# A change to a kernel

A Trainium2 kernel in Tile. Each change is traced through the code before it is run; then its result is given, and at the end why.

## The inputs

From the reference program:

~~~python
D_MODEL = 1024
BATCH = 1
SEQ = 128
DEPTH = 1
DEC_BATCH = 1
DEC_SEQ = 256
PAST_LEN = 128
GRID_W = 64
MIX_WIDTH = D_MODEL
MLSTM_WIDTH = MIX_WIDTH // 2
MLSTM_HEADS = 4
MLSTM_HEAD_DIM = MLSTM_WIDTH // MLSTM_HEADS
FOURIER_WIDTH = MIX_WIDTH - MLSTM_WIDTH
FOURIER_GROUPS = 4
FOURIER_GROUP_DIM = FOURIER_WIDTH // FOURIER_GROUPS
N_GATES = 4 * MLSTM_HEADS
Q_OFF = 0
K_OFF = MLSTM_WIDTH
V_OFF = 2 * MLSTM_WIDTH
O_OFF = 3 * MLSTM_WIDTH
G_OFF = 4 * MLSTM_WIDTH
F_OFF = G_OFF + N_GATES
IN_COLS = F_OFF + FOURIER_WIDTH
CHUNK = 128
N_EXPERTS = 32
TOP_K = 4
D_FF = D_MODEL
SWIGLU_LIMIT = 7.0
SWIGLU_ALPHA = 1.702
MOE_BLOCK = 128
DEEPNORM_ALPHA = (2 * DEPTH) ** 0.25
DEEPNORM_BETA = (8 * DEPTH) ** -0.25
LN_EPS = 1e-5
kernel_name = "hymba_mlstm_fnet_moe_deepnorm_diffusion_step"
F32 = jnp.float32
_drawn_inputs = setup_inputs
def setup_inputs(seed: int = 0) -> dict:
    key = jax.random.key(seed)
    ks = jax.random.split(key, 24)
    nrm = lambda k, s: jax.random.normal(k, s, F32)
    H, DH = MLSTM_HEADS, MLSTM_HEAD_DIM
    gate_bias = jnp.concatenate([
        0.1 * nrm(ks[0], (DEPTH, H)),
        3.0 + 0.5 * nrm(ks[1], (DEPTH, H)),
        0.1 * nrm(ks[2], (DEPTH, H)),
        3.0 + 0.5 * nrm(ks[3], (DEPTH, H)),
    ], axis=-1)
    return {
        "x_prompt": nrm(ks[4], (BATCH, SEQ, D_MODEL)),
        "x_sample": nrm(ks[5], (DEC_BATCH, DEC_SEQ, D_MODEL)),
        "state_C": 0.1 * nrm(ks[6], (DEC_BATCH, DEPTH, 2, H, DH, DH)),
        "state_n": 0.1 * nrm(ks[7], (DEC_BATCH, DEPTH, 2, H, DH)),
        "state_m": jax.random.uniform(ks[8], (DEC_BATCH, DEPTH, 2, H), F32, 0.0, 3.0),
        "c": nrm(ks[9], (DEC_BATCH, D_MODEL)),
        "c_ctx": nrm(ks[10], (D_MODEL,)),
        "w_ada": 0.5 * D_MODEL ** -0.5 * nrm(ks[11], (DEPTH, D_MODEL, 6 * D_MODEL)),
        "b_ada": 0.02 * nrm(ks[12], (DEPTH, 6 * D_MODEL)),
        "w_in": D_MODEL ** -0.5 * nrm(ks[13], (DEPTH, D_MODEL, IN_COLS)),
        "gate_bias": gate_bias,
        "mlstm_norm_w": 1.0 + 0.02 * nrm(ks[14], (DEPTH, MLSTM_WIDTH)),
        "w_out": DEEPNORM_BETA * MIX_WIDTH ** -0.5 * nrm(ks[15], (DEPTH, MIX_WIDTH, D_MODEL)),
        "ln1_w": 1.0 + 0.02 * nrm(ks[16], (DEPTH, D_MODEL)),
        "ln1_b": 0.02 * nrm(ks[17], (DEPTH, D_MODEL)),
        "router_w": D_MODEL ** -0.5 * nrm(ks[18], (DEPTH, D_MODEL, N_EXPERTS)),
        "router_b": 0.01 * nrm(ks[19], (DEPTH, N_EXPERTS)),
        "w_gate_up": D_MODEL ** -0.5 * nrm(ks[20], (DEPTH, N_EXPERTS, D_MODEL, 2 * D_FF)),
        "b_gate_up": 0.02 * nrm(ks[21], (DEPTH, N_EXPERTS, 2 * D_FF)),
        "w_down": DEEPNORM_BETA * D_FF ** -0.5 * nrm(ks[22], (DEPTH, N_EXPERTS, D_FF, D_MODEL)),
        "b_down": 0.02 * nrm(ks[23], (DEPTH, N_EXPERTS, D_MODEL)),
        "ln2_w": 1.0 + 0.02 * nrm(jax.random.fold_in(key, 101), (DEPTH, D_MODEL)),
        "ln2_b": 0.02 * nrm(jax.random.fold_in(key, 102), (DEPTH, D_MODEL)),
    }
def setup_inputs(seed=0):
    import zlib
    import numpy as np
    out = dict(_drawn_inputs(seed))
    spreads = {}
    factors = {'state_C': 7.381,
     'state_n': 8.0,
     'state_m': 8.0,
     'mlstm_norm_w': 128.49,
     'router_b': 25.33,
     'b_gate_up': 26.873,
     'b_down': 8.0,
     'ln2_w': 20.188,
     'ln2_b': 20.681}
    for name, (base, spread) in spreads.items():
        noise = np.random.default_rng([zlib.crc32(name.encode()), seed]).standard_normal(out[name].shape)
        drawn = base * np.exp(spread * noise) if base else spread * noise
        out[name] = jnp.asarray(drawn.astype(out[name].dtype))
    for name, factor in factors.items():
        out[name] = (out[name] * factor).astype(out[name].dtype)
    return out
~~~

## The kernel

This version passes the check below. Parts that the changes do not touch are left out, as marked.

~~~python
import math
from itertools import zip_longest
from contextlib import ExitStack
import numpy as np
import concourse.bass as bass
import concourse.tile as tile
from concourse import mybir
from concourse.bass import ds
from concourse._compat import with_exitstack
FT = mybir.dt.float32
FR = mybir.dt.float32r
I32 = mybir.dt.int32
# ... lines 13 to 17 left out
D = 1024
T = 384
NB = 3
H = 4
NE = 32
# ... lines 23 to 31 left out
def make_plan():
    sizes = [[64, 64]] + [KINDS[k] for k in SEQUENCE]
    units, at = [], 0
    for z in sizes:
        units.append(list(range(at, at + len(z))))
# ... lines 37 to 43 left out
UNITS, SIZES, SIZE, RANKS = make_plan()
ORDER = list(range(NE))
# ... lines 46 to 49 left out
def tables():
# ... lines 51 to 58 left out
    c[:, C_CAP:C_CAP + NE] = SIZE
# ... lines 60 to 77 left out
def tile_layer(ctx, tc, x_prompt, x_sample, state_C, state_n, state_m, c, c_ctx, w_ada, b_ada, w_in,
               gate_bias, mlstm_norm_w, w_out, ln1_w, ln1_b, router_w, router_b, w_gu, b_gu, w_dn,
               b_dn, ln2_w, ln2_b, t_cst, t_dft, t_pos, y_prompt, y_sample, new_C, new_n, new_m,
               dbg=None):
    nc = tc.nc
    PE, DVE, ACT, POOL, SP = nc.tensor, nc.vector, nc.scalar, nc.gpsimd, nc.sync
    ctx.enter_context(tc.manual_schedule())
    ringp = ctx.enter_context(tc.tile_pool(name="ring", bufs=RING))
    keep = ctx.enter_context(tc.tile_pool(name="keep", bufs=1))
# ... lines 87 to 89 left out
    def ring(a, b):
        w = ringp.tile([128, 4096], FT, name="w")
# ... lines 92 to 103 left out
    def dump(name, ap):
        if dbg and name in dbg:
            POOL.dma_start(dbg[name], ap)
    cst = keep.tile([128, C_N], FT, name="cst")
    def iota(n, e):
        io = cst[:, C_IO:C_IO + n].rearrange("p (b e s) -> p b e s", b=1, e=1)
        return io.to_broadcast([128, NB, e, n])
# ... lines 111 to 114 left out
    tX = [keep.tile([128, D], FT, name=f"tX{b}") for b in range(NB)]
# ... lines 116 to 119 left out
    og = p1.tile([128, NB, 512], FT, name="og")
    C0 = p1a.tile([128, 8, 129], FT, name="C0")
    v1 = p1a.tile([128, NB, H, 129], FT, name="v1")
# ... lines 123 to 135 left out
    SP.dma_start(cst[:, 0:128], t_cst[:, 0:128])
    for b in (1, 2):
        SP.dma_start(tX[b], x_sample[0, (b - 1) * 128:b * 128])
    SP.dma_start(crow[0:8], c.rearrange("o (k p) -> (o k) p", p=128))
    SP.dma_start(crow[8:16], c_ctx.rearrange("(k p) -> k p", p=128))
    win, ada = {}, {}
    def load_ada(g, i):
        w = ring(2, 2048)
        SP.dma_start(w, w_ada[0, i * 256:(i + 1) * 256, g * 2048:(g + 1) * 2048].rearrange("(k p) n -> p k n", p=128))
# ... lines 145 to 148 left out
    def load_win(name, off):
        w = ring(8, 512)
        SP.dma_start(w, w_in[0, :, off:off + 512].rearrange("(k p) n -> p k n", p=128))
# ... lines 152 to 154 left out
    for i, w in enumerate(ada0):
        for a in range(2):
            SP.dma_start(w[:, :, 256 * a:256 * a + 256],
                         w_ada[0, :, 1024 * a + 256 * i:1024 * a + 256 * i + 256].rearrange("(k p) n -> p k n", p=128))
        if i == 0:
            SP.dma_start(tX[0], x_prompt[0])
            SP.dma_start(wg, w_in[0, :, 2048:2064].rearrange("(k p) n -> p k n", p=128))
        for k in {0: (0,), 1: (1,), 3: (2, 3)}.get(i, ()):
            SP.dma_start(kw_[:, 2 * k:2 * k + 2], w_in[0, 256 * k:256 * k + 256, 512:1024].rearrange("(k p) n -> p k n", p=128))
    SP.dma_start(cst[:, 128:], t_cst[:, 128:])
    gb = p1.tile([128, 1], FT, name="gb")
    m0 = p1.tile([36, 1], FT, name="m0")
    POOL.memset(m0, 0.0)
    dft = p1.tile([128, 902], FT, name="dft")
    POOL.memset(csT, 0.0)
# ... lines 170 to 183 left out
    SP.dma_start(C0[:, :, 0:128], state_C[0, 0].rearrange("d h p n -> p (d h) n"))
# ... lines 185 to 191 left out
    SP.dma_start(dft, t_dft)
    wo = []
    for i in range(2):
        w = ring(8, 512)
        SP.dma_start(w, w_out[0, :, i * 512:(i + 1) * 512].rearrange("(k p) n -> p k n", p=128))
        wo.append([w])
    wo[0].append(ring(8, 512).bitcast(FR))
    early = ring(2, 2048)
    wo[0].append(ring(8, 512).bitcast(FR))
# ... lines 201 to 208 left out
    def ahead(i):
        while todo and len(cut) <= i:
            cut.append(todo.pop(0)())
    with tc.tile_pool(name="psA", bufs=1, space=PSUM, reuse_waits="tile") as psA:
# ... lines 213 to 274 left out
        for i, (hi, lo) in enumerate(wgs):
            src = wg[:, 4 * i:4 * i + 4].rearrange("p k (q n) -> p k q n", q=4)
            wide = lambda t: t.rearrange("p k (q n) -> p k q n", q=4)[:, :, :, 0:4]
            POOL.memset(hi.bitcast(FT), 0.0)
            POOL.memset(lo.bitcast(FT), 0.0)
            POOL.tensor_copy(wide(hi), src)
            POOL.tensor_sub(wide(lo), src, wide(hi).bitcast(FT))
        for q in range(4):
            POOL.dma_start(gb[32 * q:32 * q + 4], gate_bias[0, 4 * q:4 * q + 4].unsqueeze(1))
        for d in range(2):
            POOL.dma_start(m0[32 * d:32 * d + 4], state_m[0, 0, d].unsqueeze(1))
# ... lines 286 to 296 left out
        POOL.memset(rowt, 0.0)
# ... lines 298 to 324 left out
    POOL.memset(v1[:, :, :, 128:129], 1.0)
    dbn = dram.tile([2, 6 * D], FT, name="dbn")
    with tc.tile_pool(name="psB", bufs=1, space=PSUM, reuse_waits="tile") as psB:
# ... lines 328 to 348 left out
        def proj_N(n, evac, *between):
            p = [bankB(i) for i in range(3)]
            for c_ in range(4):
                w = cut[4 * n + c_]
                for b in range(NB):
# ... lines 354 to 387 left out
        def gates_3():
            ACT.activation(R[64:100], bb, AF.Exp, scale=-1.0)
            ACT.activation(fr, MM, AF.Exp, scale=-1.0, bias=m0)
            for d in range(2):
                POOL.dma_start(new_m[0, 0, d].unsqueeze(1), bb[32 * d:32 * d + 4, 127 * (1 - d):127 * (1 - d) + 1])
# ... lines 393 to 397 left out
        def columns():
# ... lines 399 to 402 left out
            for b in range(NB):
# ... lines 404 to 416 left out
        def ada_rest(g_, i):
# ... lines 418 to 425 left out
            for cnd in range(2):
                (ACT if g_ == 1 else SP).dma_start(dbn[cnd, g_ * 2048:(g_ + 1) * 2048].rearrange("(t n) -> t n", t=4), mr[cnd:128:32])
        Wt = {}
        we = p1a.tile([128, 2, H], FT, name="we")
        def weights(h):
# ... lines 431 to 440 left out
            for d in range(2):
# ... lines 442 to 446 left out
                POOL.affine_select(E[:, lo:lo + 384], E[:, lo:lo + 384], pattern=[[0, 3], [1 - 2 * d, 128]], compare_op=OP.is_ge,
# ... lines 448 to 459 left out
        def head_mm(h):
            pN = pair("n")
            pI = pair("i")
            for d in range(2):
                for b in range(NB):
# ... lines 465 to 471 left out
        def head_out(h):
# ... lines 473 to 494 left out
            for b in range(NB):
# ... lines 496 to 498 left out
        def head_norm(h):
            hh, mv = Nm.pop(h)
            rstd(mv[:, :, 1])
            for b in range(NB):
                DVE.tensor_scalar(og[:, b, h * 128:(h + 1) * 128], hh[:, b], mv[:, b, 0:1], mv[:, b, 1:2], op0=OP.subtract, op1=OP.mult)
        def heads_T():
            pT = [pair("n")[:, 0], pair("i")[:, 0], psB.tile([128, 512], FT, name="a"), bankB(1)]
            for b in range(NB):
# ... lines 507 to 534 left out
        def state_w(d):
# ... lines 536 to 538 left out
            POOL.tensor_mul(kws_[d], kn, we[:, d].unsqueeze(2).to_broadcast([128, H, 128]))
        def state(d):
# ... lines 541 to 545 left out
            SP.dma_start(new_C[0, 0, d].rearrange("h p n -> p h n"), Cn[:, :, 0:128])
# ... lines 547 to 559 left out
        def mod_loads():
            for cnd in range(2):
                SP.dma_start(sm[32 * cnd:32 * cnd + 32, 0:4], rd(dbn[cnd, 2 * D:6 * D]))
# ... lines 563 to 580 left out
        SP.dma_start(early, w_gu[0, ORDER[0], 0:256].rearrange("(k p) n -> p k n", p=128))
# ... lines 582 to 585 left out
        head_norm(0)
        head_out(2)
        for i in range(2):
            wo_split(i, 0)
        proj_N(3, ev_o, lambda: (mod_loads(), fourier_B(0), fourier_A(2), head_norm(1), head_out(3), wo_split(2, 0), wo_split(3, 0)),
               lambda: (mod_rest(), fourier_B(1), fourier_A(3), wo_split(2, 1), wo_split(3, 1)),
               lambda: (fourier_B(2), head_norm(2), head_norm(3), fourier_B(3), wo_split(0, 1)))
        ACT.dma_start(new_n[0, 0].rearrange("d h p -> h d p"), nn.rearrange("h (d p) -> h d p", d=2))
        bc = {}
        def load_bc(cnd, *names):
            for nm_, tag in names:
                t = bc[nm_, cnd] = p2.tile([128, D], FT, name=tag)
                SP.dma_start(t, bcast(dab[{"g1": 0, "A": 2, "D": 4}[nm_], cnd:cnd + 1]))
        mH = keep.tile([128, 8, T], FR, name="mH", tag="B")
        mL = bcp.tile([128, 8, T], FR, name="mL", tag="mT")
        for gr in range(4):
            split(fo[gr], mH[:, 4 + gr], mL[:, 4 + gr])
        heads_T()
        wo_split(1, 1)
        wo[1].append(ring(8, 512).bitcast(FR))
        for i in range(4, 8):
            wo_split(i, 0)
        ACT.preload_act_table_set("natural_log_exp_and_others")
        dump("og", og)
    ph1.close()
    ringh = ctx.enter_context(tc.tile_pool(name="ringh", bufs=2, reuse_waits="tile"))
    ringq = ctx.enter_context(tc.tile_pool(name="ringq", bufs=RING2 - 1, reuse_waits="tile"))
    late = ctx.enter_context(tc.tile_pool(name="late", bufs=1, reuse_waits="tile"))
    eidi = late.tile([1, NE], I32, name="eidi")
    code = late.tile([128, NB, NE], FT, name="code")
    gate = late.tile([128, NB, NE], FT, name="gate")
    PmQ = late.tile([128, NE, 4], FR, name="PmQ")
    cnts = late.tile([32, NE], FT, name="cnts")
    key = late.tile([32, NE], FT, name="key")
    sc32 = late.tile([32, NE], FT, name="sc32")
    cl = late.tile([32, 8], FT, name="cl")
    Ms = [(late.tile([128, 3], FT, name="m2", bufs=3), late.tile([128, 2, 6], FT, name="s6", bufs=3)) for _ in range(NB)]
    m2 = [late.tile([128, 3], FT, name="m3", bufs=3) for _ in range(NB)]
    aff = late.tile([128, 2, 8], FT, name="aff")
    WT = {("g", ORDER[0], 0): [early[:, k] for k in range(2)]}
    rings = [ringh, ringq, ringp, ringp, ringp, ringq, ringp]
    def slot(a, b, whole=False, hold=False):
        pool = ringp if hold else next(p for p in rings if p is not ringh or not whole)
        rings.remove(pool)
        if not hold:
            rings.append(pool)
        n = 2 if pool is ringh else 1
        return [pool.tile([128, 4096 // n], FT, name="w").rearrange("p (a b) -> p a b", a=a // n) for _ in range(n)]
    def fill(tiles, src, parts=1):
        parts = max(parts, len(tiles))
        a = src.shape[1]
        rows = [t[:, k] for t in tiles for k in range(a // len(tiles))]
        for q in range(parts):
            t, n, lo = tiles[q * len(tiles) // parts], a // parts, q * (a // parts)
            at = lo % (a // len(tiles))
            SP.dma_start(t[:, at:at + n], src[:, lo:lo + n])
        return rows
    def which(j):
        return ds(SP.value_load(eidi[0:1, j:j + 1], min_val=0, max_val=NE - 1), 1) if j > 1 else slice(j, j + 1)
    def load_gu(j):
        ex = which(j)
        for i in range(4):
            if ("g", j, i) in WT:
                continue
            WT["g", j, i] = fill(slot(2, 2048), w_gu[0, ex, i * 256:(i + 1) * 256].rearrange("o (k p) n -> p (o k) n", p=128))
            yield
    def load_dn(j):
        ex = which(j)
        if j == ORDER[-1]:
            for i, parts in enumerate((1, 2)):
                src = w_dn[0, ex, :, i * 512:(i + 1) * 512].rearrange("o (k p) n -> p (o k) n", p=128)
                WT["d", j, i] = fill(slot(8, 512), src, parts)
            return
        for i in (1, 0) if j == ORDER[0] else (0, 1):
            src = w_dn[0, ex, i * 512:(i + 1) * 512].rearrange("o (k p) n -> p (o k) n", p=128)
            if i and j == ORDER[0]:
                w, w1 = keep.tile([128, 3, D], FT, name="w0", tag="B"), mo.tile([128, D], FT, name="y1", bufs=1)
                SP.dma_start(w, src[:, 0:3])
                SP.dma_start(w1, src[:, 3])
                WT["d", j, i] = [w[:, k] for k in range(3)] + [w1]
# ... lines 666 to 672 stand in the diff
            if on_dve:
                DVE.tensor_scalar(x, pl[:, jj], aff[:, 1, j:j + 1], aff[:, 0, j:j + 1], op0=OP.mult, op1=OP.add)
            else:
                ACT.activation(x, pl[:, jj], AF.Identity, bias=aff[:, 0, j:j + 1], scale=aff[:, 1, j:j + 1])
        DVE.tensor_add(XT, XT, pc)
    p2 = ph2.enter_context(tc.tile_pool(name="p2", bufs=1, reuse_waits="tile"))
    gu0 = load_gu(ORDER[0])
    next(gu0)
    O0 = p2.tile([128, NB, 128], FT, name="O0")
    load_bc(1, ("g1", "g1c"))
    uq0 = [p2.tile([128, 4, 128], FT, name="uq")]
    sel = p2.tile([128, 4, NE], FT, name="sel")
    csb = p2.tile([128, 4, NE], FT, name="csb")
    rwA = p2.tile([128, 2, 8, NE], FT, name="rwA")
    Dc = p2.tile([128, D], FT, name="Dc")
    tiny = [p2.tile([128, 44], FT, name="tiny", bufs=2) for _ in range(2)]
    next(gu0)
    load_bc(0, ("g1", "g1"))
    prep = p2.tile([128, D], FT, name="prep")
    rwB, rw = (prep[:, q:q + 256].rearrange("p (k e) -> p k e", k=8) for q in (0, 256))
    rb, rs, mrow = prep[:, 512:544], prep[:, 768:896].rearrange("p (i e) -> p i e", i=4), prep[:32, 896:1024]
    SP.dma_start(rw, router_w[0].rearrange("(k p) n -> p k n", p=128))
    SP.dma_start(rb, bcast(router_b))
    SP.dma_start(mrow, dab[1:3].rearrange("i c (k p) -> (i c k) p", p=128))
    bc["D", 1] = Dc
    SP.dma_start(Dc, bcast(dab[4, 1:2]))
    list(gu0)
    dx = dram.tile([128, D], FT, name="dx")
    POOL.memset(sel, 0.0)
    Pm = PmQ[:, :, 0].bitcast(FT)
    POOL.memset(PmQ.bitcast(FT), 0.0)
    tri = cst[:, C_TRI:C_TRI + 128]
    ecol = cst[:32, C_E:C_E + 1]
    with tc.tile_pool(name="psC", bufs=2, space=PSUM, reuse_waits="tile") as psC:
        pp = psC.tile([128, 4, NE], FT, name="pp", bufs=1)
        plg = psC.tile([128, 3, NE], FT, name="lg", bufs=1)
        pm0 = [psC.tile([128, 512], FT, name="pm")]
        pu0 = [psC.tile([128, 4, 128], FT, name="pu")]
        xt = [psC.tile([128, 4, 128], FT, name="xt") for _ in range(2)]
        uq = {}
        halves = (slice(0, 512), slice(512, 1024))
        Pj = {}
        def out_rows(b, i, between={}, part=None):
            if part != 1:
                Pj[b, i] = pm0.pop() if pm0 else psC.tile([128, 512], FT, name="pm")
            pm = Pj[b, i]
            bs = slice(b * 128, (b + 1) * 128)
            for n, k in enumerate((4, 5, 6, 7, 0, 1, 2, 3)):
                if n in between:
                    between[n]()
                yield
                m, w = (mH[:, k, bs], mL[:, k, bs]), [t[:, k] for t in wo[i][1:]]
                for t, (x, y) in enumerate(terms(m, w)):
                    if part is None or part == (t != 1):
                        PE.matmul(pm, x, y, start=(n == 0 and t == (part == 0) and part != 1), stop=(n == 7 and t == 2 and part != 0))
        def out_mm(*args):
            weave(out_rows(*args))
        def out_half(b, i):
            p, x = Pj.pop((b, i)), tX[b][:, halves[i]]
            DVE.tensor_mul(p, p, bc["g1", 0 if b else 1][:, halves[i]])
            yield
            DVE.scalar_tensor_tensor(x, x, ALPHA, p, op0=OP.mult, op1=OP.add)
            yield
            DVE.bn_stats(Ms[b][1][:, i], x)
            if i:
                yield
                DVE.bn_aggr(Ms[b][0][:, 0:2], Ms[b][1])
        def weave(*gs):
            for _ in zip_longest(*gs):
                pass
        def out_norm(b):
            mean, rs_, nm = (Ms[b][0][:, q:q + 1] for q in range(3))
            rstd(rs_)
            ACT.activation(nm, mean, AF.Copy, scale=-1.0)
            ACT.activation(nm, nm, AF.Copy, scale=rs_)
            if b:
                ACT.activation(tX[b], tX[b], AF.Identity, bias=nm, scale=rs_)
                return
            nc_ = p2.tile([128, D], FT, name="g1c")
            ACT.activation(nc_, tX[b], AF.Identity, bias=nm, scale=rs_)
            ACT.dma_start(dx, nc_)
            context.append(nc_)
# ... lines 755 to 836 left out
        def gather_0(b, *js):
            for jj in range(*js):
                if b == 0 and jj % 4 == 0:
                    xc.append(psC.tile([128, 512], FT, name="pm").rearrange("p (c n) -> p c n", c=4))
# ... lines 841 to 844 left out
        wo[1].append(ringq.tile([128, 4096], FT, name="w").rearrange("p (a b) -> p a b", a=8).bitcast(FR))
# ... lines 846 to 853 left out
        gu1 = load_gu(ORDER[1])
# ... lines 855 to 881 left out
        cTr = late2.tile([96, 2 * NB * 128], FT, name="cT")
        cT = cTr[0:32].rearrange("p (i b n) -> p i b n", i=2, b=NB)
# ... lines 884 to 898 left out
        for q in range(4):
            POOL.dma_start(raw[32 * q:32 * q + 32].rearrange("e (g n) -> e g n", g=2),
                           b_gu[0].rearrange("e (g n) -> e g n", g=2)[:, :, 256 * q:256 * q + 256])
        split(raw, bgu[:, 0], bgu[:, 1])
        POOL.dma_start(rows1[0:2], ln1_w.rearrange("o (h n) -> (o h) n", h=2))
        POOL.dma_start(rows1[2:4], ln1_b.rearrange("o (h n) -> (o h) n", h=2))
        POOL.tensor_scalar(rows1, rows1, ALPHA, None, op0=OP.mult)
        POOL.dma_start(rows[0:4], dab[3].rearrange("c (h n) -> (c h) n", h=2))
        POOL.dma_start(rows[4:6], ln2_w.rearrange("o (h n) -> (o h) n", h=2))
        POOL.dma_start(rows[6:8], ln2_b.rearrange("o (h n) -> (o h) n", h=2))
# ... lines 909 to 914 left out
    tH = [mo.tile([128, D], FR, name=f"tH{b}", bufs=1) for b in range(NB)]
    tL = []
    def halve(b):
        low = mo.tile([128, D], FR, name="y0", bufs=1)
        ACT.activation(tH[b], tX[b], AF.Copy)
        DVE.tensor_sub(low, tX[b], tH[b].bitcast(FT))
        tL.append(keep.tile([128, D], FR, name="tL", tag=f"tX{b}"))
        POOL.tensor_copy(tL[b], low.bitcast(FT))
    def marks(*units):
        O = mo.tile([128, NB, 256], FR, name="O", bufs=1)
        for q, (sizes, ccol) in enumerate(units):
            i, at = 0, 128 * q
            while i < len(sizes):
                n = sizes[i]
                e = next((q for q in range(len(sizes) - i) if sizes[i + q] != n), len(sizes) - i)
                DVE.tensor_tensor(O[:, :, at:at + e * n].rearrange("p b (e s) -> p b e s", e=e), iota(n, e),
                                  ccol[:, :, i:i + e].unsqueeze(3).to_broadcast([128, NB, e, n]), op=OP.is_equal)
                i, at = i + e, at + e * n
        return O
    def gather_one(O, m):
        XT = mo.tile([128, 2, 8, 128], FT, name="XT", bufs=1)[:, 0]
        for i in range(2):
            pl, pc = (bank().rearrange("p (c n) -> p c n", c=4)[:, :, :m] for _ in range(2))
            for jj in range(4):
                for b in range(NB):
# ... lines 940 to 947 left out
    def gather_two(O):
        XT = mo.tile([128, 2, 8, 128], FT, name="XT", bufs=1)
        for i in range(4):
            pl, pc = (bank().rearrange("p (c n) -> p c n", c=2) for _ in range(2))
            for jj in range(2):
                for b in range(NB):
# ... lines 954 to 959 left out
    def unit(u, sizes, gcol_, XT, O, q=0):
# ... lines 961 to 963 left out
        at = c_ = 0
        for n in sizes:
            U[u]["parts"].append([(at + o, t, c_ + q_, o) for q_, (o, t) in enumerate(PARTS[n])])
            at, c_ = at + n, c_ + len(PARTS[n])
        O = O[:, :, 128 * q:128 * q + m].bitcast(FT)
        def spreader():
# ... lines 970 to 972 left out
            for b in range(NB):
                PE.transpose(p[:m, b * 128:(b + 1) * 128], O[:, b], ident)
            for b in range(NB):
                PE.matmul(p[:m, T:T + e], O[:, b], gcol_[:, b], start=(b == 0), stop=(b == NB - 1), skip_group_check=True)
# ... lines 977 to 983 left out
    def gate_up(j, u, at, wts, bias, between={}):
        parts, XT = U[u]["parts"][at], U[u]["XT"]
        ks = (2, 3, 0, 1, 4, 5, 6, 7) if j == ORDER[0] else range(8)
# ... lines 987 to 1034 left out
    def last_steps(j, light):
        u = UNIT[j]
        at = UNITS[u].index(j)
        first = 3 if light else 1
        if len(U[u]["parts"][at]) == 1:
            return {first: [lambda: act_T(j, u, at, 0)]}
        return {first: [lambda: act_T(j, u, at, 0), lambda: act(j, u, at, 1)], 7 if light else 5: [lambda: act_T(j, u, at, 1)]}
    LAST = UNIT[ORDER[-1]]
# ... lines 1043 to 1063 left out
    def spread(u):
        y, OT = U[u]["y"], U[u]["OT"]
        for b in range(NB):
            for hf in range(2):
                p = bank()
                if u == 0:
                    PE.matmul(p, cT[:, 1, b], bdn[:, hf * 512:(hf + 1) * 512], start=True, stop=False)
                for q in range(2):
                    PE.matmul(p, OT[:, b * 128:(b + 1) * 128], y[q][:, hf * 512:(hf + 1) * 512].bitcast(FR), start=(u != 0 and q == 0), stop=(q == 1))
                a = yacc[:, b, hf * 512:(hf + 1) * 512]
                if u == 0:
                    ACT.activation(a, p, AF.Copy)
                else:
                    DVE.tensor_add(a, a, p)
        del U[u]
    def unit_cols(u, t):
        return t[:, :, UNITS[u][0]:UNITS[u][-1] + 1]
    def units(us, O=None):
        O = marks(*((SIZES[u], unit_cols(u, code)) for u in us)) if O is None else O
        XTs = gather_two(O) if len(us) == 2 else (XT0,)
        return [unit(u, SIZES[u], unit_cols(u, gate), XTs[q], O, q) for q, u in enumerate(us)]
    done = {u: 0 for u in range(len(UNITS))}
    started = {0}
    ready = []
    def finish(i):
        j = ORDER[i]
        u = UNIT[j]
        down(j, u, UNITS[u].index(j), [WT.pop(("d", j, q)) for q in range(2)])
        done[u] += 1
        if done[u] == len(UNITS[u]):
            ready.append(u)
    def sort_2():
        po = bank()
        PE.matmul(po[:32, NE:NE + 1], tri[:32, :32], cl[:, 5:6], start=True, stop=True)
        DVE.tensor_copy(cl[:, 6:7], po[:32, NE:NE + 1])
        DVE.tensor_add(cl[:, 7:8], cl[:, 6:7], cl[:, 5:6])
        itr = cst[:32, C_ITM:C_ITM + ITEMS]
        DVE.tensor_scalar(itm[:, 0], itr, cl[:, 6:7], None, op0=OP.is_ge)
        DVE.scalar_tensor_tensor(itm[:, 0], itr, cl[:, 7:8], itm[:, 0], op0=OP.is_lt, op1=OP.mult)
        DVE.tensor_scalar(itm[:, 1], itr, cl[:, 6:7], 32.0, op0=OP.subtract, op1=OP.mult)
        DVE.scalar_tensor_tensor(itm[:, 1], itm[:, 1], cl[:, 3:4], itm[:, 0], op0=OP.add, op1=OP.mult)
        for i, src in enumerate((code, gate)):
            pt = bank()
            for b in range(NB):
                PE.transpose(pt[:32, b * 128:(b + 1) * 128], src[:, b], ident)
            ACT.activation(cT[:, i].rearrange("p b n -> p (b n)"), pt[:32, :T], AF.Copy)
    def sort_3():
        pq = bank()[:, :2 * NB * NE].rearrange("p (i b n) -> p i b n", i=2, b=NB)
        for i in range(2):
            for b in range(NB):
                PE.matmul(pq[:, i, b], cT[:, i, b], Pm[:32], start=True, stop=True)
        DVE.tensor_copy(code, pq[:, 0])
        DVE.tensor_copy(gate, pq[:, 1])
        pe_ = bank()
        PE.matmul(pe_[:1, 0:ITEMS], ecol, itm[:, 0], start=True, stop=True)
        PE.matmul(pe_[:1, ITEMS:ITEMS + 1], cl[:, 5:6], ones[:32, 0:1], start=True, stop=True)
        DVE.tensor_copy(iti, pe_[:1, 0:ITEMS + 1])
    later = dict(zip((0,), units((0,))))
    load_dn(ORDER[0])
    def final_row(at, r, fb):
        for hf in range(2):
            p = bank()
            src, lo = (rows, 32) if r < 4 else (rows1, 64)
            n_ = src.shape[0]
            c_ = lo + 2 * (r % 4) + hf
            PE.matmul(p, ident[lo:lo + n_, c_:c_ + 1].to_broadcast([n_, 128]), src, start=True, stop=True)
            ACT.activation(fb[:, at, hf * 512:(hf + 1) * 512], p, AF.Copy)
    def fold(b):
        for eng, hs in ((DVE, slice(0, 640)), (POOL, slice(640, 1024))):
            x, y = xw[:, hs], yacc[:, b, hs]
            if b:
                eng.tensor_add(x, tL[b][:, hs].bitcast(FT), tH[b][:, hs].bitcast(FT))
            eng.tensor_mul(x, x if b else tX[0][:, hs], fb[:, 2, hs])
            eng.tensor_mul(y, y, fb[:, 0 if b else 1, hs])
            eng.tensor_add(y, y, x)
            eng.tensor_add(y, y, fb[:, 3, hs])
    R = {}
    def preload(b):
        for hf in range(2):
            R[b, hf] = psR.tile([128, 512], FT, name="r")
            PE.matmul(R[b, hf], ident, yacc[:, b, hf * 512:(hf + 1) * 512], start=True, stop=True)
    assert len(UNITS) % 2 and len(UNITS[LAST]) > 2 and SIZE[ORDER[-1]] == SIZE[ORDER[-2]] == 32
# ... lines 1146 to 1154 stand in the diff
            O = marks(*((SIZES[q], unit_cols(q, code)) for q in new))
        if i == NE - 3:
            ACT.dma_start(tX[0], dx)
        if i == NE - 1:
            psM.close()
            psR = ctx.enter_context(tc.tile_pool(name="psR", bufs=6, space=PSUM, reuse_waits="tile"))
            ps = ctx.enter_context(tc.tile_pool(name="psX", bufs=2, space=PSUM, reuse_waits="tile"))
            for k, b in ((3, 1), (5, 2), (7, 0)):
                inside.setdefault(k, []).append(lambda b=b: preload(b))
        if i and i + 2 < NE:
            if i == NE - 4:
                fb = slot(4, 1024, hold=True)[0]
                POOL.memset(fb[:, 0, 0:1], 0.0)
            list(load_gu(ORDER[i + 2]))
        if i and i + 1 < NE:
            load_dn(ORDER[i + 1])
        gate_up(j, u, UNITS[u].index(j), [WT.pop(("g", j, q)) for q in range(4)], PmQ[:, j], inside)
        if i == 0:
            list(load_gu(ORDER[2]))
            load_dn(ORDER[1])
        if new:
            started.update(new)
            if i <= 1:
                O = marks(*((SIZES[q], unit_cols(q, code)) for q in new))
        while ready:
            spread(ready.pop())
        if i == NE - 1:
            for r in (2, 3):
                final_row(r, r, fb)
            act_T(j, u, len(UNITS[u]) - 1, 0)
        if i:
            finish(i - 1)
        if i == 1:
            yacc = keep.tile([128, NB, D], FT, name="yacc", tag="B")
# ... lines 1189 to 1197 stand in the diff
        if i == NE - 2:
            while ready:
                spread(ready.pop())
            xw = U[LAST - 1, "XT"].rearrange("p k n -> p (k n)")
            for b in (1, 2, 0):
                fold(b)
        if i == NE - 4:
            for at, r in enumerate((0, 1, 4, 5)):
                final_row(at, r, fb)
    def spread_last(OT, b, hf, y):
        PE.matmul(R[b, hf], OT[:, b * 128:(b + 1) * 128].bitcast(FT), y[:, hf * 512:(hf + 1) * 512], start=False, stop=True, skip_group_check=True)
    j = ORDER[-1]
    u = UNIT[j]
    rows_ = U[u]["m"]
    m, f, lo, gcol = 32, 256, rows_ - 32, U[u]["parts"][-1][0][2]
    y2 = [xw[:rows_], U[u]["y"][0]]
    for cnd in range(2):
        DVE.tensor_mul(y2[cnd][:lo], y2[1][:lo], fb[:lo, cnd])
    s6 = [t[1] for t in Ms]
    ACT.preload_act_table_set("natural_log_exp_and_others")
    aT = S.pop(j)["aT"]
    q = [bank() for _ in range(2)]
    w = [WT.pop(("d", j, hf)) for hf in range(2)]
    def last_down(hf, *ks):
        for k in range(*ks):
            for h in range(2):
                at = m * (2 * hf + h)
                PE.matmul(q[hf][at:at + m, :f], aT[:, k, :m], w[hf][k][:, h * f:h * f + f], start=(k == 0), stop=(k == 7))
    def last_y(hf, cnd):
        for h in (2 * hf, 2 * hf + 1):
            DVE.scalar_tensor_tensor(y2[cnd][lo:, h * f:h * f + f], q[hf][m * h:m * h + m, :f], U[u]["gc"][m * h:m * h + m, gcol:gcol + 1],
                                     fb[m * h:m * h + m, cnd, h * f:h * f + f], op0=OP.mult, op1=OP.mult)
    def last_sum(b, hf):
        spread_last(U[u]["OT"], b, hf, y2[0 if b else 1])
    last_down(0, 8)
    last_y(0, 0)
    last_y(0, 1)
    last_down(1, 4)
    last_sum(1, 0)
    DVE.bn_stats(s6[1][:, 0], R[1, 0])
    last_sum(2, 0)
    last_down(1, 4, 8)
    last_sum(0, 0)
    last_y(1, 0)
    last_sum(1, 1)
    DVE.bn_stats(s6[2][:, 0], R[2, 0])
    last_sum(2, 1)
    last_y(1, 1)
    last_sum(0, 1)
    def final_norm(again=False):
        def stats(b):
            if again or not b:
                DVE.bn_stats(s6[b][:, 0], R[b, 0])
            DVE.bn_stats(s6[b][:, 1], R[b, 1])
            DVE.bn_aggr(m2[b][:, 0:2], s6[b])
            rstd(m2[b][:, 1:2])
        halves_ = [slice(0, 512), slice(512, 1024)]
        def scale(b):
            mean, rs, nm = (m2[b][:, q:q + 1] for q in range(3))
            DVE.scalar_tensor_tensor(nm, mean, -1.0, rs, op0=OP.mult, op1=OP.mult)
            for hf, hs in enumerate(halves_):
                ACT.activation(yacc[:, b, hs], R[b, hf], AF.Identity, bias=nm, scale=rs)
        def norm(b, eng=None):
            r, dst = yacc[:, b], y_sample[0, (b - 1) * 128:b * 128] if b else y_prompt[0]
            for hf, hs in enumerate(halves_):
                if eng is None:
                    DVE.scalar_tensor_tensor(r[:, hs], R[b, hf], m2[b][:, 0:1], fb[:, 2, hs], op0=OP.subtract, op1=OP.mult)
                    DVE.scalar_tensor_tensor(r[:, hs], r[:, hs], m2[b][:, 1:2], fb[:, 3, hs], op0=OP.mult, op1=OP.add)
                else:
                    eng.tensor_mul(r[:, hs], r[:, hs], fb[:, 2, hs])
                    eng.tensor_add(r[:, hs], r[:, hs], fb[:, 3, hs])
                SP.dma_start(dst[:, hs], r[:, hs])
                yield
        stats(1)
        stats(2)
        scale(2)
        n1, n2 = norm(1), norm(2, POOL)
        next(n1)
        stats(0)
        next(n2)
# ... lines 1278 to 1284 left out
    class Stream:
# ... lines 1286 to 1289 left out
        def __getitem__(self, i):
            i += self.at
            while self.issued < min(i + 2, 6):
# ... lines 1293 to 1297 left out
                SP.dma_start(self.view(q), src.rearrange("o (k p) n -> p (o k) n", p=128))
# ... lines 1299 to 1302 left out
    with tc.For_i(0, it, 1) as i:
        SP.dma_start(tX[0], dx)
        for q in range(2):
            SP.dma_start(AB[:, q], bcast(dab[2 + 2 * q, 1:2]))
# ... lines 1307 to 1310 left out
        POOL.memset(oc, 0.0)
        DVE.tensor_copy(oc[:32, 4:6], itm[:, :, ds(i, 1)].rearrange("p a o -> p (a o)"))
        ob = PmQ[:, 0]
        POOL.memset(ob.bitcast(FT), 0.0)
# ... lines 1315 to 1317 left out
        for a in range(2):
            for b in range(NB):
                PE.matmul(p[:, a * NB + b:a * NB + b + 1], cT[:, a, b], oc[:32, 4:5], start=True, stop=True)
# ... lines 1321 to 1323 left out
        wts = Stream(ds(SP.value_load(iti[0:1, ds(i, 1)], min_val=0, max_val=NE - 1), 1))
# ... lines 1325 to 1328 left out
        wts.at = 4
# ... lines 1330 to 1343 left out
def kernel(**inputs):
# ... lines 1345 to 1352 left out
    for name, a in named:
        a = _np.ascontiguousarray(a)
        arrays[f"in_{name}_dram"] = a
        args.append(nc.dram_tensor(f"in_{name}_dram", a.shape, _mybir.dt.from_np(a.dtype), kind="ExternalInput").ap())
    for i, (shape, dtype) in enumerate(_OUTS):
        dt = _mybir.dt.from_np(_np.dtype(dtype))
        args.append(nc.dram_tensor(f"out_{i}_dram", shape, dt, kind="ExternalOutput").ap())
# ... lines 1360 to 1363 left out
~~~

## The check

Each version is built for the chip and then run in the instruction-level simulator with its race detector on. The run must end, and the outputs must be finite and agree with the reference within bounds. A version can fail by a data race, a semaphore race, a deadlock, NaN or inf, wrong values, a read of memory that it has not written, or a refusal by the build. The simulator fills memory that was never written with NaN and refuses most reads of bytes that still belong to an earlier tile. Tile gives a tile its slot at its first write; tiles of one tag take their slots in the order in which the code first writes them, while other ready work may be reordered; a deadlock over slots is found when the kernel is built.

## Change 1, to the kernel above

~~~diff
--- before.py
+++ after.py
@@ -666,7 +666,7 @@
                 continue
             WT["d", j, i] = fill(slot(4, 1024), src)
         if j == ORDER[0]:
-            rings.insert(1, ringp)
+            rings.insert(0, ringp)
     def modulate(XT, k, pl, pc, on_dve):
         for jj in range(pl.shape[1]):
             j, x = k + jj, XT[:, jj]
@@ -1146,9 +1146,12 @@
     whole = False
     for i, j in enumerate(ORDER):
         u = UNIT[j]
-        inside = {0: [lambda: [halve(b) for b in range(NB)]], 2: [sort_2], 5: [sort_3]} if i == 0 else last_steps(ORDER[i - 1], SIZE[j] == 32)
+        inside = {0: [lambda: [halve(b) for b in range(NB)]]} if i == 0 else last_steps(ORDER[i - 1], SIZE[j] == 32)
         if i and u in later:
             inside.setdefault(4, []).append(later.pop(u))
+        if i == 1:
+            inside.setdefault(2, []).append(sort_2)
+            inside.setdefault(6, []).append(sort_3)
         v = UNIT[ORDER[i + 1]] if i + 1 < NE else None
         new = (v, v + 1) if v is not None and v not in started else ()
         if new and i > 1:
@@ -1189,9 +1192,9 @@
         if new:
             later.update(zip(new, units(new, O)))
             later.pop(v)()
-        if i == 1:
+        if i == 2:
             bdn = slot(4, 1024, whole=True)[0][:32, 0]
-            SP.dma_start(bdn, b_dn[0])
+            POOL.dma_start(bdn, b_dn[0])
         if LAST in started and not whole:
             tX = [keep.tile([128, D], FT, name="dx", tag="tX0")]
             whole = True
~~~

### Trace

1. The hunks, in order.
- `rings.insert(1, ringp)` becomes `rings.insert(0, ringp)`: the order in which pools are taken for tag "w".
- `sort_2` and `sort_3` move from steps 2 and 5 of `gate_up` at i=0 to steps 2 and 6 at i=1. They touch `cl`, `itm`, `cT`, `code`, `gate`, `iti` and PSUM banks from `bank()`.
- The `bdn` slot and its load move from the bottom of i=1 to the bottom of i=2, and the DMA moves from SP to POOL.

2. Ring order. `rings` starts as h,q,p,p,p,q,p. `early` covers gu0 part 0, so `load_gu(0)` takes h,q,p. `load_gu(1)` takes p,p,q,p if its generator is exhausted in the omitted lines. `load_dn(0)` takes h for i=0, while i=1 goes to `keep` and `mo`. That leaves q,p,p,p,q,p,h. The old insert gives q,p,p,p,p,q,p,h; the new one gives p,q,p,p,p,q,p,h. Does the swap alone put a load behind a later reader? Loads go gu2, dn1, gu3, dn2 and so on, six per expert, and reads follow in the same order. With eight entries, each load replaces the one eight earlier. The swap keeps that distance and only exchanges two neighbours, so by itself it closes.

3. Sort placement. Which reads come before the moved writes?
- `marks` for the first new units runs under `if i <= 1`, after `gate_up` at i=1. UNIT of experts 0 and 1 is 0, so `new` is first non-empty at i=1, with v=1. Those marks read `code` after step 6.
- The unit 0 spreader is inserted at step 4 of i=1 and now reads `gate[:,:,0:2]` before `sort_3`. Is that wrong? `which(j)` uses a fixed slice for j of 0 and 1, and unit 0 was marked from unsorted `code` even before the change. Those two columns are therefore meant to stay in place; the lines that build `Pm` are left out.
- Outside the sorts, `cT` is next read by `spread(0)` and the final loop, both later than i=1.
- `eidi`, read by `load_gu(2)` at i=0, is not written by either sort.
No printed line breaks here.

4. The `bdn` operand. `b_dn` is float32 in DRAM and the slot is FT in SBUF, so the POOL DMA needs no cast and is legal. The transfer covers `[:32, 0]`, the 32 rows that the matmul reads.

5. Which slot does `bdn` take? Number the loads from gu2 and apply the new order.
- i=0: gu2 = 0–3 in p,q,p,p; dn1 = 4,5 in p,q.
- i=1: gu3 = 6–9 in p,h,p,q; dn2 = 10,11 in p,p.
- i=2: gu4 = 12–15 in p,q,p,h; dn3 = 16,17 in p,q.
- Then `bdn`, load 18, takes p.
The latest `ringp` tenants before it are 10 and 11 (dn2), 12 and 14 (gu4), and 16 (dn3).

6. How many slots has `ringp`? RING is in an omitted line. The list has four p entries at first; `early` occupies one more slot, and the inserted entry accounts for that slot once `gate_up(0)` has read it. The `wo` allocations agree: two raw tiles, `early` and two split tiles make five, and the next `ring(8, 512)` is written after further splits. Five is the count that the printed rotation implies. A sixth slot would put load 8 (gu3) in question instead, and `gate_up(3)` reads that early enough.

7. When are the tenants read, and when is `bdn` needed? `finish(i - 1)` reads dn. At i=2, `finish(1)` makes `done[0]` equal 2 and appends unit 0 to `ready`, but `while ready: spread(ready.pop())` stands above it in the body. So `spread(0)` runs at i=3, after `gate_up(3)` and before `finish(2)`. Its first matmul reads `bdn[:, hf * 512:(hf + 1) * 512]`.
- dn2 (10, 11) is read in `finish(2)`, after `spread(0)`.
- gu4 (12, 14) is read in `gate_up(4)`, at i=4.
- dn3 (16) is read in `finish(3)`, at i=4.
With five slots, every tenant that `bdn` could replace is read on PE after `spread(0)`. The POOL DMA waits for that read, while the PE matmul in `spread(0)` waits for the DMA. This is a cycle, and moving the DMA off SP does not break it.

8. Before the change `bdn` was load 12, taken at the bottom of i=1. It replaced load 4, dn1, which `finish(1)` reads at i=2, a whole trip before `spread(0)`. So the move to i=2 creates the cycle. With the old insert, load 18 would also replace load 10, so the first hunk is not the cause.

9. Weighing. The sort move and the POOL issue show no printed fault. The slot cycle through `bdn`, dn2 and `spread(0)` does not depend on timing, since PE order is fixed under `manual_schedule`. It rests on `ringp` having five slots, as its list entries imply. The forecast is a deadlock over slots, found when the kernel is built.

Verdict before the run: it deadlocks (chance of passing: 8 in 100).

### Result

The version deadlocked.

~~~text
DeadlockException: Deadlock detected!
Tile w_2402 (needed by I-2403, InstDMACopy from kernel.py::1197) is waiting for a slot of tag 'w' (without tag= or offset=, a tile's tag is its name) of pool 'ring' (bufs=5); all of that tag's slots are held by w_2069, w_2071, w_2301, w_2305, w_2320.
If the tiles on a line above must be live at the same time, raise bufs= for their tag or give some of them another tag.
  line 1363, in kernel: with _tile.TileContext(nc) as tc:
~~~

## Trying a fix

Step 7 found it: w_2402 is `bdn`; w_2069 and w_2071 are dn2, w_2301 and w_2305 gu4, w_2320 dn3. They fill bufs=5 and outlast `spread(0)`. Restoring i=1 lets `bdn` replace dn1, which `finish(1)` reads earlier; the POOL issue stays.

~~~diff
--- before.py
+++ after.py
@@ -1193,5 +1193,5 @@
             later.update(zip(new, units(new, O)))
             later.pop(v)()
-        if i == 2:
+        if i == 1:
             bdn = slot(4, 1024, whole=True)[0][:32, 0]
             POOL.dma_start(bdn, b_dn[0])
~~~

As load 12, `bdn` replaces load 4, dn1; `finish(1)` frees that slot at i=2 and `spread(0)` follows at i=3. The POOL queue may now wait for `finish(1)`, which would close a new cycle if left-out `act` code needs POOL. The passing version's `POOL.memset` on `fb` waits similarly for dn27, so that seems unlikely. The moved sorts were not reached by a run; their values and banks remain the main risk. Chance of passing: 77 in 100.

The patched version passed the check.

The run confirms that `if i == 1` cures the fault for the check, with the later sorts, `rings.insert(0, ringp)` and the POOL issue kept; it was not run on a chip. What is given up is the later place of `bdn`. No run tested any one of those kept hunks alone. Reading tile numbers as dn2, gu4 and dn3 rests on the rotation count, and the forecast on `act` guessed at left-out lines.

## Why change 1 failed

The rule that decides the case: a tile's first write waits while all slots of its tag are held, so the last use of at least one tenant must not itself depend on that write, directly or through program order on an engine whose order is fixed, as here by `manual_schedule`. Here the tenants and `bdn` are all read on PE, so PE order decides. The message supplies the wait; the code supplies the order.

Before the change, `bdn` was taken at the bottom of i=1, where the slot it replaced was released by `finish(1)`, a trip ahead of `spread(0)`.

On a chip. The build stops while the instructions are being ordered, so no program exists and nothing reaches a chip.

The trace in hindsight. Steps 5 to 7 decided it and hold: load 18, five `ringp` tenants, and `spread(0)` ahead of `finish(2)`.

Step 6 inferred five slots because RING is left out; the message's pool size confirms it. Step 2 relied on left-out lines for the second `load_gu` being exhausted; the holders' pattern fits that but does not name it.

Step 3 left open whether `sort_3` at i=1 keeps columns 0 and 1 in place, since the lines building `Pm` are left out. The patched version keeps the later sorts, `rings.insert(0, ringp)` and the POOL DMA, so together they pass this check.

To carry over. When a tile is allocated later from a rotating pool, count the tenants holding all its slots, and check that the last use of at least one of them does not wait for the new tile's first write, directly or, on an engine whose order is fixed as by `manual_schedule`, behind work in its program order that waits for it. Where one engine reads both in an order fixed by `manual_schedule`, that last use must come before the new tile's first reader.
